# A change to a kernel

A Trainium2 kernel in raw Bass for eight cores. Each change is traced through the code before it is run; then its result is given, and at the end why.

## The inputs

From the reference program:

~~~python
D_MODEL = 1024
BATCH = 8
SEQ = 2048
DEPTH = 2
DEC_BATCH = 128
DEC_SEQ = 1
A_WIDTH = D_MODEL * 3 // 8
A_DK = 64
A_DV = 64
A_HEADS = A_WIDTH // A_DK
B_WIDTH = D_MODEL * 3 // 8
B_DV = 64
B_HEADS = B_WIDTH // B_DV
B_DK = B_DV // 2
B_QK = B_HEADS * B_DK
GLA_RANK = 16
GLA_TAU = 16.0
C_WIDTH = D_MODEL - A_WIDTH - B_WIDTH
C_GROUP = 16
C_GROUPS = C_WIDTH // C_GROUP
C_STATE = 64
MIX_WIDTH = A_WIDTH + B_WIDTH + C_WIDTH
CHUNK = 64
NORM_EPS = 1e-6
IN_SIZES = (A_WIDTH, A_WIDTH, A_WIDTH, A_WIDTH, B_QK, B_QK, B_WIDTH, B_WIDTH, GLA_RANK, C_WIDTH, C_WIDTH)
IN_TOTAL = sum(IN_SIZES)
def setup_inputs(seed: int = 0) -> dict:
    key = jax.random.key(seed)
    ks = jax.random.split(key, 32)
    f32 = jnp.float32
    def nrm(k, shape, scale):
        return jax.random.normal(k, shape, f32) * scale
    log_dt = jax.random.uniform(ks[20], (DEPTH, C_GROUPS), f32,
                                minval=math.log(1e-3), maxval=math.log(1e-1))
    a_im = math.pi * jnp.arange(C_STATE, dtype=f32)
    return {
        'x_prompt': nrm(ks[0], (BATCH, SEQ, D_MODEL), 1.0),
        'x_sample': nrm(ks[1], (DEC_BATCH, DEC_SEQ, D_MODEL), 1.0),
        'state_hgrn': nrm(ks[2], (DEPTH, DEC_BATCH, A_HEADS, A_DK, A_DV), 0.5),
        'state_gla': nrm(ks[3], (DEPTH, DEC_BATCH, B_HEADS, B_DK, B_DV), 1.0),
        'state_s5_re': nrm(ks[4], (DEPTH, DEC_BATCH, C_GROUPS, C_STATE), 0.5),
        'state_s5_im': nrm(ks[5], (DEPTH, DEC_BATCH, C_GROUPS, C_STATE), 0.5),
        'norm_g': 1.0 + nrm(ks[6], (DEPTH, D_MODEL), 0.02),
        'w_in': nrm(ks[7], (DEPTH, D_MODEL, IN_TOTAL), D_MODEL ** -0.5),
        'hg_lb_logits': nrm(ks[8], (DEPTH, A_WIDTH), 0.5),
        'hg_norm_g': 1.0 + nrm(ks[9], (DEPTH, A_WIDTH), 0.02),
        'gla_w2': nrm(ks[10], (DEPTH, GLA_RANK, B_QK), GLA_RANK ** -0.5),
        'gla_b2': nrm(ks[11], (DEPTH, B_QK), 0.01),
        'gla_norm_g': 1.0 + nrm(ks[12], (DEPTH, B_WIDTH), 0.02),
        's5_A_re': -0.5 + nrm(ks[13], (DEPTH, C_GROUPS, C_STATE), 0.01),
        's5_A_im': a_im + nrm(ks[14], (DEPTH, C_GROUPS, C_STATE), 0.01),
        's5_B_re': nrm(ks[15], (DEPTH, C_GROUPS, C_STATE, C_GROUP), (2 * C_GROUP) ** -0.5),
        's5_B_im': nrm(ks[16], (DEPTH, C_GROUPS, C_STATE, C_GROUP), (2 * C_GROUP) ** -0.5),
        's5_C_re': nrm(ks[17], (DEPTH, C_GROUPS, C_GROUP, C_STATE), C_STATE ** -0.5),
        's5_C_im': nrm(ks[18], (DEPTH, C_GROUPS, C_GROUP, C_STATE), C_STATE ** -0.5),
        's5_D': nrm(ks[19], (DEPTH, C_WIDTH), 1.0),
        's5_log_dt': log_dt,
        's5_w_glu': nrm(ks[21], (DEPTH, C_WIDTH, C_WIDTH), C_WIDTH ** -0.5),
        's5_b_glu': nrm(ks[22], (DEPTH, C_WIDTH), 0.01),
        'w_out': nrm(ks[23], (DEPTH, MIX_WIDTH, D_MODEL), MIX_WIDTH ** -0.5),
        'final_norm_g': 1.0 + nrm(ks[24], (D_MODEL,), 0.02),
    }
~~~

## The kernel

This version passes the check below. Parts that the changes do not touch are left out, as marked.

~~~python
import math
import numpy as np
import ml_dtypes
from contextlib import ExitStack
import concourse.bass as bass
import concourse.mybir as mybir
from concourse.bass_utils import run_bass_kernel_spmd
F32 = mybir.dt.float32
BF16 = mybir.dt.bfloat16
I32 = mybir.dt.int32
AF = mybir.ActivationFunctionType
ALU = mybir.AluOpType
AX = mybir.AxisListType
NCORES = 8
D = 1024
INT = 3216
EPS = 1e-6
NT = 16
NP = NT // 2
NL = 2
# ... lines 21 to 64 left out
def pair_at(p):
    for l in range(NL):
        if NP * l <= p - BUBBLE * l < NP * (l + 1):
            return p - BUBBLE * l
    return None
# ... lines 70 to 94 left out
def build():
    nc = bass.Bass("TRN2", target_bir_lowering=False, dynamic_dma_scratch_size=8192)
    es = ExitStack()
    with es:
        NTOK = NT * 128
        NTOT = NT * NL
# ... lines 101 to 108 left out
        xsm = din("xsm", [16, D])
# ... lines 110 to 132 left out
        y0s = dint("y0s", [16, D])
# ... lines 134 to 179 left out
        X = b16("X", [128, 2, 8, 64])
# ... lines 181 to 183 left out
        TT = f32("TT", [128, 2112])
        th = X[:, :, :, :].rearrange("p r q n -> p (r q n)").bitcast(F32)
# ... lines 186 to 198 left out
        sx_in, sxb, sx = TT[0:16, 0:1024], TT[0:16, 1024:1536].bitcast(BF16), TT[0:16, 1024:2048]
# ... lines 200 to 235 left out
        dve_s = Steps(s["dve_s"], ["xs", "hk", "gz", "gq", "R0", "R1", "x1", "x1b", "R2", "R3", "ys", "R4", "R5", "R6", "R7", "ms0", "R8", "R9",
                                   "R10", "R11", "ms1", "oc", "ob0", "ob1", "mix", "r0", "r1"])
# ... lines 238 to 241 left out
        TAIL = (NP, NP)
        def tensor_program(pe):
# ... lines 244 to 310 left out
            def blk_T(T, n):
                P, c, a = T // 2, T % 2, BANK["T"][n]
                weights_ready(P, 24)
                pe.wait_ge(*freed["A%d" % a])
                for k in range(8):
                    i = pe.matmul(A[a][:, :], lhsT=hT[P % 2][:, k, c * 128:(c + 1) * 128], rhs=win[:, k, C_IA + 512 * n:C_IA + 512 * n + 512],
                                  start=(k == 0), stop=(k == 7))
                i.then_inc(s["T%d" % n], 1)
                freed["A%d" % a] = s["T%de" % n], T + 1
            def lg(P):
                pe.wait_ge(s["GLe"], 2 * P + 2)
                pe.wait_ge(s["w2l"], 16 * (P // NP + 1))
                pe.wait_ge(*freed["M"])
                for b in range(2):
                    i = pe.matmul(M[0:96, b * 256:(b + 1) * 256], lhsT=w2s[96:112, b * 96:(b + 1) * 96], rhs=rbT[96:112, :],
                                  tile_position=(96, 0))
                i.then_inc(s["lg"], 1)
                freed["M"] = s["lgx"], P + 1
# ... lines 329 to 405 left out
            def mix_transposes(T):
                pe.wait_ge(s["mix"], T + 1)
                pe.wait_ge(*freed["M"])
                for k in range(6):
                    i = pe.transpose(bf(M)[:, k * 128:(k + 1) * 128], mixb[:, k * 128:(k + 1) * 128], ident)
                i.then_inc(s["mxT"], 1)
                freed["M"] = s["mxe"], T + 1
# ... lines 413 to 422 left out
            def s5_out(Q, kc):
                pe.wait_ge(s["X"], Q + 1)
# ... lines 425 to 427 left out
                for r in range(4):
# ... lines 429 to 432 left out
                    for half in range(2):
                        for ri in range(2):
                            i = pe.matmul(o[:, half * 64:half * 64 + 64], lhsT=Cm[:, ri, q, 1 + 4 * half:5 + 4 * half, :].rearrange("p k e -> p (k e)"),
                                          rhs=X[:, ri, q, :], start=False, stop=(half == 1 and ri == 1))
# ... lines 437 to 446 left out
            def out_proj(T, n):
                a = "A%d" % BANK["o"][n] if T % 2 else "R%d" % n
                if n == 0:
                    weights_ready(T // 2, 30)
                    pe.wait_ge(s["mxe"], T + 1)
                    pe.wait_ge(s["oc"], T // 4 + 1)
                pe.wait_ge(*freed[a])
                for k in range(8):
                    w = mixT[:, T % NMT, k, :] if k < 6 else oc[:, k - 6, (T % 4) * 128:(T % 4 + 1) * 128]
                    i = pe.matmul(OB(T, n), lhsT=w, rhs=wout[:, k, n * 512:(n + 1) * 512], start=(k == 0), stop=(k == 7))
                i.then_inc(s["o%d" % n], 1)
                freed[a] = s["r%d" % n], T + 1
# ... lines 459 to 519 left out
                    for k in range(2):
                        i = pe.matmul(S[:, kc * 16:(kc + 1) * 16], lhsT=wgl[:, k, kc * 128:(kc + 1) * 128], rhs=ygs[:, k, :],
                                      start=(k == 0), stop=(k == 1))
                i.then_inc(*pe_s.up("gl"))
                freed["S"] = act_s.at("th", l)
            def sample_out(l):
                pe.wait_ge(*dve_s.at("mix", l))
                pe.wait_ge(*freed["A0"])
                for k in range(6):
                    i = pe.transpose(bf(A[0])[:, k * 16:(k + 1) * 16], sgs[:, k * 128:(k + 1) * 128], ident[0:16, 0:16])
                i.then_inc(*pe_s.up("mT"))
                freed["A0"] = act_s.at("mT", l)
                pe.wait_ge(*act_s.at("mT", l))
                pe.wait_ge(*dve_s.at("oc", l))
                for n in (0, 1):
                    pe.wait_ge(*freed["A%d" % n])
                    for k in range(8):
                        i = pe.matmul(A[n][0:16, :], lhsT=mTs[:, k, :], rhs=wout[:, k, n * 512:(n + 1) * 512], start=(k == 0), stop=(k == 7))
                    i.then_inc(*pe_s.up("o%d" % n))
                    freed["A%d" % n] = dve_s.at("r%d" % n, l)
            pe.wait_ge(s["ld_c"], 48)
            for i in range(-2, LAST + 1):
                Pm2, Pm1, P0, P1, P2 = (pair_at(i + d) for d in (-2, -1, 0, 1, 2))
                Qi = P0 // 2 if P0 is not None and P0 % 2 else None
                Qo = Pm1 // 2 if Pm1 is not None and Pm1 % 2 else None
                G = [i - pos(NP * l) for l in range(NL)]
                if Qo is not None:
                    s5_out(Qo, 0)
                    s5_out(Qo, 1)
                if P0 is not None:
                    blk_T(2 * P0, 0)
# ... lines 551 to 569 stand in the diff
                    att_H(2 * P0 + 1)
                    k_transposes(2 * P0 + 1)
                if P2 is not None:
                    x_transposes(2 * P2)
                if P1 is not None:
                    blocks_FA(P1)
                if Qo is not None:
                    s5_glu(Qo, 0)
                if P0 is not None:
                    for n in range(3):
                        blk_T(2 * P0 + 1, n)
                    att_G(2 * P0 + 1)
                    state(2 * P0 + 1)
                if Qo is not None:
                    s5_glu(Qo, 1)
                for l in range(NL):
                    if G[l] == 4:
                        sample_s5(l)
                if P1 is not None:
# ... lines 589 to 600 stand in the diff
                    elif G[l] == 4:
                        sample_y(l)
# ... lines 603 to 611 stand in the diff
                    if G[l] == 2:
                        sample_in(l)
                    if G[l] == 0:
                        tables_B(l)
                        tables_T(l)
                    elif G[l] == TAIL[l]:
                        sample_out(l)
        def scalar_program(a):
            own = Own(s["act_own"])
            def act(out, in_, func, **kw):
                return a.activation(out=out, in_=in_, func=func, **kw)
            def silu_set():
                a.preload_act_table_set("silu_and_others")
            def lnexp_set():
                a.preload_act_table_set("natural_log_exp_and_others")
            def tables_lb(l):
                a.wait_ge(*dve_p.at("dl", l))
                act(hs[:, 0:3], hs[:, 0:3], AF.Tanh, scale=0.5)
                act(c1h[:, :], c1h[:, :], AF.Tanh, scale=0.5).then_inc(*act_p.up("th"))
                lnexp_set()
                act(pv(l, "ldt"), pv(l, "ldt"), AF.Exp).then_inc(*act_p.up("dt"))
                a.wait_ge(*dve_p.at("c", l))
                act(lnc[:, :], c1[:, :], AF.Ln).then_inc(*act_p.up("lnc"))
            def tables_sin(l):
                s1, s2, sm = S1_, S2_, SM[l]
                silu_set()
                a.wait_ge(*dve_p.at("grid", l))
                act(s1[:, 0:520], g1_, AF.Abs)
                act(s1[:, 592:664], s1[:, 520:592], AF.Abs).then_inc(*own.up())
                act(FI[:, :, :].rearrange("p q n -> p (q n)"), g1_, AF.Sin)
                act(sm[:, 168:240], s1[:, 520:592], AF.Sin)
# ... lines 643 to 658 left out
            def square_x(T):
                a.wait_ge(s["ldx"], 16 * (T + 1))
                a.wait_ge(s["xT"], T)
                a.wait_ge(s["sqy"], max(0, T - T % 2 - NT - 8))
                act(xs[:, :], xin[:, :], AF.Square, accum_out=rs_x[:, 0:1]).then_inc(s["sqx"], 1)
# ... lines 664 to 673 left out
            def move_G(P, n):
# ... lines 675 to 678 left out
                if n:
                    a.wait_ge(s["lg"], P)
                    i = act(rbT[96:112, :], b[96:112, 0:256], AF.Copy)
                i.then_inc(s["GLe"], 1)
            def move_k(T):
                a.wait_ge(s["kTr"], T + 1)
                a.wait_ge(s["st"], T)
                act(kt[:, :], bf(M)[:, 0:576], AF.Copy).then_inc(s["kt"], 1)
# ... lines 687 to 700 left out
            def move_T(T, n):
# ... lines 702 to 704 left out
                if T == NT:
# ... lines 706 to 709 left out
                elif n == 1:
                    a.wait_ge(s["mix"], max(0, T - 1))
# ... lines 712 to 717 left out
            def square_o(T):
                a.wait_ge(s["oG"], T + 1)
                a.wait_ge(s["mix"], T)
                act(m1[:, :].rearrange("p (a b) -> p a b", a=2), o3(), AF.Square).then_inc(s["osq"], 1)
            def move_mix(T):
                a.wait_ge(s["mxT"], T + 1)
                a.wait_ge(s["o1"], max(0, T - NMT + 1))
                if T in (4, NT):
                    a.wait_ge(*dve_p.at("Gp", T // NT))
                    a.wait_ge(*pool_p.at("Cm", T // NT))
                act(mixT[:, T % NMT, :, :].rearrange("p k t -> p (k t)"), bf(M)[:, 0:768], AF.Copy).then_inc(s["mxe"], 1)
            def log_g(P):
                a.wait_ge(s["lg"], P + 1)
# ... lines 731 to 770 left out
            def square_y(T, nx):
                a.wait_ge(s["r1"], T + 1)
                a.wait_ge(s["r0"], T + 1)
                a.wait_ge(s["fin"], max(0, T - NT - 1))
                a.wait_ge(s["xT"], nx)
                a.wait_ge(s["sqy"], T - NT)
                act(xs[:, :], xr[T % 2][:, :], AF.Square, accum_out=rs_f[:, T % 2, 0:1]).then_inc(s["sqy"], 1)
            def sample_sq(l):
                a.wait_ge(s["ld_xs"], 16 * (2 * l + 1))
                act(sxb, sx_in, AF.Square, accum_out=ssm[0:16, 0:1]).then_inc(*act_s.up("sq"))
            def sample_hT(l):
                a.wait_ge(*pe_s.at("xT", l))
                act(hTs[:, :, :].rearrange("p k t -> p (k t)"), bf(A[0])[:, 0:128], AF.Copy).then_inc(*act_s.up("hT"))
# ... lines 784 to 816 left out
            def sample_gelu(l):
                a.wait_ge(*dve_s.at("ys", l))
                act(ygs[:, :, :].rearrange("p k t -> p (k t)"), ysS.rearrange("p k t -> p (k t)"), AF.Gelu_apprx_tanh).then_inc(*act_s.up("yg"))
            def sample_tanh(l):
                a.wait_ge(*pe_s.at("gl", l))
                for kc in range(2):
                    i = act(thS[:, kc, :], S[:, kc * 16:(kc + 1) * 16], AF.Tanh, scale=0.5, bias=hbg[:, kc:kc + 1])
                i.then_inc(*act_s.up("th"))
            def sample_mT(l):
                a.wait_ge(*pe_s.at("mT", l))
                act(mTs[:, 0:6, :].rearrange("p k t -> p (k t)"), bf(A[0])[:, 0:96], AF.Copy).then_inc(*act_s.up("mT"))
            def sample_sq2(l):
                a.wait_ge(*dve_s.at("r1", l))
                act(TT[0:16, 0:512].bitcast(BF16), sx, AF.Square, accum_out=ssm[0:16, 0:1]).then_inc(s["ssq2"], 1)
            a.wait_ge(s["ld_c"], 48)
            for i in range(-2, LAST + 1):
                Pm2, Pm1, P0, P1, P2 = (pair_at(i + d) for d in (-2, -1, 0, 1, 2))
                Qo = Pm1 // 2 if Pm1 is not None and Pm1 % 2 else None
                G = [i - pos(NP * l) for l in range(NL)]
                if Qo is not None:
                    a.preload_act_table_set("gelu_apprx_tanh_and_others")
                    gelu(Qo, 0)
                    gelu(Qo, 1)
                    for l in range(NL):
                        if G[l] == 6:
                            sample_gelu(l)
                silu_set()
                if i == NP:
                    tables_lb(1)
                    silu_set()
# ... lines 847 to 857 stand in the diff
                    tables_lb(0)
                    silu_set()
                for l in range(NL):
                    if G[l] == 2:
                        sample_sq(l)
# ... lines 863 to 868 stand in the diff
                if P2 is not None:
                    move_hT(2 * P2)
                if P1 is not None:
                    tanh_f(P1, 0)
                    tanh_f(P1, 1)
                if Qo is not None:
                    tanh_glu(Qo, 0)
                if P0 is not None:
                    for n in range(3):
                        move_T(2 * P0 + 1, n)
                if Qo is not None:
                    tanh_glu(Qo, 1)
# ... lines 881 to 902 stand in the diff
                    tables_sin(0)
                lnexp_set()
# ... lines 905 to 910 stand in the diff
                    exps(P1)
                for l in range(NL):
                    if G[l] == 4:
                        sample_eG(l)
                if Pm2 is not None and Pm2 >= NP:
                    nx = NTOT if P2 is None else 2 * P2 + 2
                    square_y(2 * Pm2, nx)
                    square_y(2 * Pm2 + 1, nx)
                for l in range(NL):
                    if G[l] == 2:
                        silu_set()
                        sample_in(l)
                    if G[l] == 0:
                        move_tables(l)
                    elif G[l] == TAIL[l]:
                        sample_mT(l)
                        if l == NL - 1:
                            sample_sq2(l)
        def vector_program(v):
            own = Own(s["dve_own"])
            def serial(i):
                i.then_inc(*own.up())
                v.wait_ge(*own.now())
            def mul(out, x, y):
                return v.tensor_tensor(out=out, in0=x, in1=y, op=ALU.mult)
            def add(out, x, y):
                return v.tensor_tensor(out=out, in0=x, in1=y, op=ALU.add)
            def sub(out, x, y):
                return v.tensor_tensor(out=out, in0=x, in1=y, op=ALU.subtract)
            def scale(out, x, c):
# ... lines 941 to 1078 left out
            def scans(P):
# ... lines 1080 to 1082 left out
                serial(v.tensor_reduce(out=hs[:, :], in_=l3[:, :, 0:64], axis=AX.X, op=ALU.add))
# ... lines 1084 to 1086 left out
                serial(v.tensor_reduce(out=gs[:, :], in_=g3[:, :, 0:64], axis=AX.X, op=ALU.add))
# ... lines 1088 to 1100 left out
            def state_in(T):
# ... lines 1102 to 1105 left out
                if T % NT == 0:
# ... lines 1107 to 1145 left out
            def reduce_o(T):
                v.wait_ge(s["osq"], T + 1)
                v.wait_ge(s["rs"], T)
                v.tensor_reduce(out=rs_h[:, 0, :], in_=m1[:, :].rearrange("p (h v) -> p h v", h=12), axis=AX.X,
                                op=ALU.add).then_inc(s["ms"], 1)
            def mix(T):
                v.wait_ge(s["rs"], T + 1)
                v.wait_ge(s["mxT"], T)
                o4 = O[:, :].rearrange("p (a b) -> p a b", a=2)[:, :, 0:384].rearrange("p a (h v) -> p a h v", h=6)
                r3 = rs_h[:, 1, :].rearrange("p (a h) -> p a h", a=2)
                mul(m1[:, :].rearrange("p (a h v) -> p a h v", a=2, h=6), o4, bl(r3, 64)).then_inc(s["mx1"], 1)
                v.wait_ge(s["mx1"], T + 1)
                v.wait_ge(s["T2e"], T + 1)
                if T % NT == 0:
                    v.wait_ge(*pool_p.at("Cm", T // NT))
                mul(mixb[:, :], m1[:, :], sg[:, T % 2, :]).then_inc(s["mix"], 1)
            def s5_e(Q, ri):
# ... lines 1163 to 1165 left out
                if ri == 0:
                    if n == 0 and l:
                        v.wait_ge(s["ss_y"], 16)
                    elif n == 1:
                        v.wait_ge(s["scr"], 112 * (l + 1))
                    elif n > 1:
# ... lines 1172 to 1178 left out
            def s5_scan(Q):
# ... lines 1180 to 1198 left out
                sub(X[:, 0, :, :], TA[0].rearrange(q64, q=8), TB[0].rearrange(q64, q=8))
                add(X[:, 1, :, :], TA[1].rearrange(q64, q=8), TB[1].rearrange(q64, q=8)).then_inc(s["X"], 1)
# ... lines 1201 to 1218 left out
            def final(T):
                v.wait_ge(s["rsy"], T - NT + 1)
                serial(scale(rs_f[:, T % 2, 2:3], rs_f[:, T % 2, 1:2], D ** 0.5))
                stt(xr[T % 2][:, :], xr[T % 2][:, :], rs_f[:, T % 2, 2:3], gfr[:, :], ALU.mult, ALU.mult).then_inc(s["fin"], 1)
            def sample_xs(l):
                v.wait_ge(*pool_s.at("rstd", l))
                scale2(sxb, sx_in, ssm[0:16, 2:3], D ** 0.5).then_inc(*dve_s.up("xs"))
# ... lines 1226 to 1233 left out
            def sample_read(l, k):
# ... lines 1235 to 1237 left out
                v.tensor_reduce(out=o_, in_=KV[k % 2].rearrange("p (k v) -> p v k", k=8), axis=AX.X, op=ALU.add).then_inc(*dve_s.up("R%d" % k))
# ... lines 1239 to 1241 left out
                if part == (7, 3)[m]:
                    serial(mul(ob[:, 2, :], ob[:, m, :], ob[:, m, :]))
                    v.tensor_reduce(out=ssm[0:96, 3 + m:4 + m], in_=ob[:, 2, :], axis=AX.X, op=ALU.add).then_inc(*dve_s.up("ms%d" % m))
# ... lines 1245 to 1272 left out
            def sample_mix(l):
                v.wait_ge(s["ldo"], 32 * (l + 1))
                mul(sgs[:, :], so_, sgs[:, :]).then_inc(*dve_s.up("mix"))
            def sample_res(l):
                v.wait_ge(s["ld_xs"], 32 * (l + 1))
                for n in range(2):
                    v.wait_ge(*pe_s.at("o%d" % n, l))
                    x_ = sx[:, n * 512:(n + 1) * 512]
                    add(x_, x_, A[n][0:16, :]).then_inc(*dve_s.up("r%d" % n))
            def sample_final():
                v.wait_ge(s["rstd2"], 1)
                serial(scale(ssm[0:16, 7:8], ssm[0:16, 2:3], D ** 0.5))
                stt(sx, sx, ssm[0:16, 7:8], gfr[0:16, :], ALU.mult, ALU.mult).then_inc(s["yo"], 1)
            v.memset(zz[:, :], 0.0)
            v.memset(Cm[:, :, :, :, :].rearrange("p r q k e -> p (r q k e)"), 0.0).then_inc(s["init"], 1)
            v.memset(attH[64:128, :, :, 0:64], 0.0)
            v.memset(attG[64:128, :, :, 0:64], 0.0).then_inc(s["init"], 1)
            v.wait_ge(s["ld_c"], 48)
            v.wait_ge(s["init"], 2)
            for i in range(-2, LAST + 1):
                Pm2, Pm1, P0, P1 = (pair_at(i + d) for d in (-2, -1, 0, 1))
                Qi = P0 // 2 if P0 is not None and P0 % 2 else None
                Qo = Pm1 // 2 if Pm1 is not None and Pm1 % 2 else None
                G = [i - pos(NP * l) for l in range(NL)]
                if i == -2:
                    tables_lb(0)
                    tables_bias(0)
                    tables_EF(0)
                    scale_win(0, 0)
                    tables_F(0)
                    scale_win(0, 1)
                    tables_B(0)
# ... lines 1305 to 1316 stand in the diff
                    elif G[l] == 5:
                        sample_read(l, 5)
                    elif G[l] == 7:
                        sample_read(l, 11)
                if P0 is not None:
                    mask_H(2 * P0)
                if Qi is not None:
                    s5_e(Qi, 0)
                if P0 is not None:
                    mask_G(2 * P0)
                    state_out(2 * P0)
                if Qi is not None:
                    s5_e(Qi, 1)
                for l in range(NL):
                    if G[l] == 0 and l:
                        tables_G(l, 0)
                    if G[l] == 4:
                        sample_read(l, 0)
                    elif G[l] == 6:
                        sample_read(l, 6)
                if P0 is not None:
                    state_in(2 * P0 + 1)
                    mask_H(2 * P0 + 1)
                    reduce_o(2 * P0)
                for l in range(NL):
                    if G[l] == 0:
                        tables_G(l, 4)
                    elif G[l] == 4:
                        sample_read(l, 1)
                    elif G[l] == 6:
# ... lines 1347 to 1349 left out
                if P0 is not None:
                    mask_G(2 * P0 + 1)
                    state_out(2 * P0 + 1)
                    mix(2 * P0)
# ... lines 1354 to 1361 left out
                for l in range(NL):
                    if G[l] == 2:
                        sample_xs(l)
                    elif G[l] == 4:
                        sample_s5(l)
                        sample_read(l, 2)
                    elif G[l] == 6:
                        sample_read(l, 8)
                if Qi is not None:
                    s5_scan(Qi)
                if Pm2 is not None:
                    residual(2 * Pm2)
                for l in range(NL):
                    if G[l] == 4:
                        sample_read(l, 3)
                    elif G[l] == 6:
                        sample_read(l, 9)
                if P1 is not None:
                    scans(P1)
                for l in range(NL):
                    if G[l] == 4:
                        sample_ys(l)
                if Pm2 is not None:
                    residual(2 * Pm2 + 1)
                if i == NP:
                    tables_B(1)
                for l in range(NL):
                    if G[l] == 4:
                        sample_read(l, 4)
                    elif G[l] == 6:
# ... lines 1392 to 1398 stand in the diff
                for l in range(NL):
                    g = G[l]
                    if g == 3:
                        sample_keys(l)
                    elif g == 7:
                        sample_gate(l)
                        for m in range(2):
                            sample_norm(l, m)
                    elif g == TAIL[l]:
                        sample_mix(l)
                        sample_res(l)
                        if l == NL - 1:
                            sample_final()
                if i == 0:
                    scale_wout(0)
                if i == NP - 1:
                    scale_win(1, 0)
                    scale_win(1, 1)
                if i == NP + 2:
                    scale_wout(1)
        def gpsimd_program(p):
            own = Own(s["pool_own"])
            def serial(i):
                i.then_inc(*own.up())
                p.wait_ge(*own.now())
            def power(out, x, n):
                r, c = x.shape
                serial(p.tensor_scalar(out=x, in0=x, scalar1=n * EPS, scalar2=None, op0=ALU.add))
                return p.tensor_tensor(out=out, in0=x, in1=mhalf[0:r, 0:c], op=ALU.pow)
            def weights_in(l, c):
                p.wait_ge(s[("FA", "ZU", "T2")[c]], NT * l)
                if l:
                    p.wait_ge(*pe_s.at("UC", l - 1))
                c0_, c1_ = CHUNKS[c]
                for h in range(2):
                    p.dma_start(out=win[:, 4 * h:4 * h + 4, c0_:c1_], in_=w_in[l, :, 4 * h:4 * h + 4, c0_:c1_]).then_inc(s["win%d" % c], 16)
            def weights_out(l):
                p.wait_ge(s["o1"], NT * l)
                if l:
                    p.wait_ge(*pe_s.at("o1", l - 1))
                for h in range(2):
                    p.dma_start(out=wout[:, 4 * h:4 * h + 4, :], in_=w_out[l, :, 4 * h:4 * h + 4, :]).then_inc(s["wout"], 16)
            def weights_gate(l):
                p.wait_ge(s["lg"], NP * l)
                if l:
                    p.wait_ge(*pe_s.at("z", l - 1))
                p.dma_start(out=w2s[96:112, :], in_=w2[l, :, :]).then_inc(s["w2l"], 16)
            def weights_glu(l):
                p.wait_ge(s["gl"], 8 * l)
                if l:
                    p.wait_ge(*pe_s.at("gl", l - 1))
                p.dma_start(out=wgl[:, :, :].rearrange("p k e -> p (k e)"), in_=wglu[l, :, :]).then_inc(s["wgll"], 16)
            def tables_C(l):
# ... lines 1452 to 1457 stand in the diff
                Cr, Ci = (pv(l, n).rearrange("p (q c) -> p q c", q=8) for n in ("Cr", "Ci"))
                a_, b_ = (t.rearrange(k16, k=3, q=8) for t in PT)
                sh = [128, 3, 8, 16]
                for k0 in (0, 3, 6):
                    for ri, (Pa, Xa, Pb, Xb) in enumerate(((Pr3, Cr, ni3, Ci), (nr3, Ci, ni3, Cr))):
                        p.tensor_tensor(out=a_, in0=Pa[:, k0:k0 + 3, :].unsqueeze(3).broadcast_to(sh), in1=Xa.unsqueeze(1).broadcast_to(sh),
                                        op=ALU.mult)
                        serial(p.tensor_tensor(out=b_, in0=Pb[:, k0:k0 + 3, :].unsqueeze(3).broadcast_to(sh),
                                               in1=Xb.unsqueeze(1).broadcast_to(sh), op=ALU.mult))
                        for h in range(2):
                            p_ = slice(64 * h, 64 * h + 64)
                            i = p.tensor_tensor(out=Cm[p_, ri, :, k0:k0 + 3, 16 * h:16 * h + 16].rearrange("p q k c -> p k q c"), in0=a_[p_], in1=b_[p_], op=ALU.add)
                        if (k0, ri) != (6, 1):
                            serial(i)
                i.then_inc(*pool_p.up("Cm"))
                p.wait_ge(*pool_p.at("Cm", l))
            def sample_state(l, k):
                m, part = SST[k]
                b = (bhH, bhG)[m]
                q_, v_, k_ = (1, 2, 3) if m == 0 else (1, 3, 2)
                S0 = TT[0:96, (k % 3) * 512:(k % 3 + 1) * 512]
                S03, K3 = (x.rearrange("p (k v) -> p k v", k=8) for x in (S0, KV[k % 2]))
                ks = slice(part * 8, part * 8 + 8)
                if k == 0:
                    p.wait_ge(*dve_s.at("gq", l))
                if k == 8:
                    p.wait_ge(*act_s.at("eG", l))
                if k > 1:
                    p.wait_ge(*dve_s.at("R%d" % (k - 2), l))
                if k % 6 == 0:
                    p.wait_ge(s["X"], 4 * l + 2 + k // 6)
# ... lines 1489 to 1503 left out
            def rstd_y(T):
                p.wait_ge(s["sqy"], T - NT + 1)
# ... lines 1506 to 1514 left out
            for i in range(-2, LAST + 1):
                Pm2, P0, P2 = (pair_at(i + d) for d in (-2, 0, 2))
# ... lines 1517 to 1531 left out
                if P2 is not None:
                    scale_x(2 * P2)
                for l in range(NL):
# ... lines 1535 to 1537 left out
                    elif G[l] in (4, 6):
# ... lines 1539 to 1544 left out
                if P2 is not None:
                    scale_x(2 * P2 + 1)
# ... lines 1547 to 1557 left out
                if i == NP:
                    p.wait_ge(s["ss_y"], 16)
# ... lines 1560 to 1562 left out
                if Pm2 is not None and Pm2 >= NP:
                    rstd_y(2 * Pm2)
                    rstd_y(2 * Pm2 + 1)
                for l in range(NL):
# ... lines 1567 to 1570 left out
                    elif G[l] == TAIL[l] and l == NL - 1:
# ... lines 1572 to 1574 left out
        def sync_program(sp):
# ... lines 1576 to 1579 left out
            def x_load(T):
                l = T // NT
                sp.wait_ge(s["xs"], T)
                if l:
                    sp.wait_ge(s["sty%d" % (T % 2)], 16 * ((T - NT) // 2 + 1))
                sp.dma_start(out=xin[:, :], in_=(y0 if l else xp)[(T % NT) * 128:(T % NT + 1) * 128, :]).then_inc(s["ldx"], 16)
            def r_load(T):
                l = T // NT
                sp.wait_ge(s["sty%d" % (T % 2)], 16 * (T // 2))
                sp.dma_start(out=xr[T % 2][:, :], in_=(y0 if l else xp)[(T % NT) * 128:(T % NT + 1) * 128, :]).then_inc(
                    s["ldr%d" % (T % 2)], 16)
            def y_store(T):
                if T >= NT:
                    sp.wait_ge(s["fin"], T - NT + 1)
                    dst = yp
                else:
                    sp.wait_ge(s["r1"], T + 1)
                    sp.wait_ge(s["r0"], T + 1)
                    dst = y0
                sp.dma_start(out=dst[(T % NT) * 128:(T % NT + 1) * 128, :], in_=xr[T % 2][:, :]).then_inc(s["sty%d" % (T % 2)], 16)
# ... lines 1600 to 1627 left out
                        sp.dma_start(out=yg[32 * r:32 * r + 32, :, :].rearrange("p k (h t n) -> p t (k h) n", h=2, t=4)[:, t],
                                     in_=y4[32 * t:32 * t + 32, r, :, :].rearrange("p k x -> p (k x)")).then_inc(s["y4"], 16)
            def state_load(l, k):
                m, part = SST[k]
                sp.wait_ge(s["X"], 4 * l + (2 if k < 6 else 3))
                if k > 2:
                    sp.wait_ge(*pool_s.at("P%d" % (k - 3), l))
                sp.wait_ge(s["stq%d" % (k % 3)], 16 * (4 * l + k // 3))
                sp.dma_start(out=TT[0:96, (k % 3) * 512:(k % 3 + 1) * 512],
                             in_=(st_hg, st_gl)[m][l, :, part * 512:(part + 1) * 512]).then_inc(s["ldq%d" % (k % 3)], 16)
            def state_store(l, k):
                m, part = SST[k]
                sp.wait_ge(*pool_s.at("S%d" % k, l))
                sp.dma_start(out=(hgs, gls)[m][l, :, part * 512:(part + 1) * 512],
                             in_=TT[0:96, (k % 3) * 512:(k % 3 + 1) * 512]).then_inc(s["stq%d" % (k % 3)], 16)
            def head_out(l, m):
                sp.wait_ge(*dve_s.at("ob%d" % m, l))
                sp.dma_start(out=scr_o[m, :, :], in_=ob[:, m, :]).then_inc(s["so"], 16)
            def head_in(l, m):
                sp.wait_ge(s["so"], 32 * (l + 1))
                sp.dma_start(out=so_[:, m * 384:(m + 1) * 384], in_=scr_o[m].rearrange("(b h) v -> b (h v)", h=6)).then_inc(s["ldo"], 16)
            sp.dma_start(out=cb[:, :], in_=cb_d[:, :]).then_inc(s["ld_c"], 16)
            sp.dma_start(out=cf[:, :], in_=cf_d[:, :]).then_inc(s["ld_c"], 16)
            sp.dma_start(out=ng[:, :], in_=normg[:, :]).then_inc(s["ld_c"], 16)
            params(0)
            for i in range(-2, LAST + 1):
                Pm2, Pm1, P0, P1, P2 = (pair_at(i + d) for d in (-2, -1, 0, 1, 2))
                G = [i - pos(NP * l) for l in range(NL)]
                if P2 is not None:
                    x_load(2 * P2)
                if i == NP - 1:
# ... lines 1659 to 1674 stand in the diff
                        sp.dma_start(out=sx, in_=(y0s if l else xsm)[:, :]).then_inc(s["ld_xs"], 16)
                for l in range(NL):
                    if G[l] in (4, 6):
                        state_store(l, 3 * G[l] - 12)
                        state_load(l, 3 * G[l] - 9)
                if P2 is not None:
                    x_load(2 * P2 + 1)
                for l in range(NL):
                    if G[l] in (4, 6):
                        for k in range(3 * G[l] - 11, 3 * G[l] - 9):
                            state_store(l, k)
# ... lines 1686 to 1696 stand in the diff
                            state_store(l, k)
                        if G[l] == 4:
                            sp.wait_ge(*dve_s.at("x1", l))
                            sp.dma_start(out=xfs[l, :, :], in_=x1[:, :, :, :].rearrange("p r q b -> p (r q b)")).then_inc(s["st_xs"], 16)
                    elif G[l] in (3, 5):
                        for k in range(3):
                            state_load(l, k + 3 * (G[l] - 3))
                    elif G[l] == 7:
                        head_out(l, 0)
                        head_out(l, 1)
                    elif G[l] == TAIL[l]:
                        if l == 0:
                            sp.wait_ge(*dve_s.at("r1", l))
                            sp.dma_start(out=y0s[:, :], in_=sx).then_inc(s["ss_y"], 16)
                        else:
                            sp.wait_ge(s["yo"], 1)
                            sp.dma_start(out=ysm[:, :], in_=sx).then_inc(s["ss_y"], 16)
                if P0 is not None and P0 % NP == NP - 1:
                    l = P0 // NP
                    sp.wait_ge(s["Sfin"], l + 1)
                    sp.dma_start(out=hgp[l].rearrange("(j a) k v -> (a k) j v", a=2), in_=SH[:, :, :]).then_inc(s["st_S"], 16)
# ... lines 1718 to 1723 stand in the diff
                sp.wait_ge(s["stq%d" % j], 16 * 4 * NL)
            sp.wait_ge(s["st_S"], 32 * NL)
            sp.wait_ge(s["st_xf"], 16 * NL)
            sp.wait_ge(s["st_xs"], 16 * NL)
            sp.wait_ge(s["ss_y"], 32)
        sync_program(nc.sync)
        gpsimd_program(nc.gpsimd)
        scalar_program(nc.scalar)
        vector_program(nc.vector)
        tensor_program(nc.tensor)
    return nc
_NC_CACHE = {}
def kernel(**inp):
    return kernel_impl(inp)
def states(x):
    b, n = x.shape[0], x.shape[-1]
    return x.reshape(b, 8, 2, 64, n).transpose(0, 2, 3, 1, 4).reshape(b, 128, 8, n)
def kernel_impl(inp):
    f32 = np.float32
    g = lambda k: np.ascontiguousarray(np.asarray(inp[k], dtype=f32))
    cf, cb = make_consts()
    if "nc" not in _NC_CACHE:
        _NC_CACHE["nc"] = build()
    nc = _NC_CACHE["nc"]
    x_prompt, x_sample = g("x_prompt"), g("x_sample")
    shg, sgl, sre, sim = g("state_hgrn"), g("state_gla"), g("state_s5_re"), g("state_s5_im")
    w_in = np.ascontiguousarray(g("w_in")[:, :, COLS].reshape(2, 8, 128, INT).transpose(0, 2, 1, 3))
    w_out = np.ascontiguousarray(g("w_out").reshape(2, 8, 128, D).transpose(0, 2, 1, 3))
    par = np.zeros((2, 128, NPAR), f32)
    def put(name, x, rows=128):
# ... lines 1754 to 1779 left out
    for c in range(NCORES):
# ... lines 1781 to 1783 left out
        m["xsm"] = np.ascontiguousarray(x_sample[sl, 0, :])
# ... lines 1785 to 1791 left out
    y_prompt = np.stack([R[c]["yp"] for c in range(NCORES)], 0).reshape(8, NT * 128, D)
# ... lines 1793 to 1803 left out
~~~

## The check

Each version is built for the chip and then run in the instruction-level simulator with its race detector on. The run must end, and the outputs must be finite and agree with the reference within bounds. A version can fail by a data race, a semaphore race, a deadlock, NaN or inf, wrong values, a read of memory that it has not written, or a refusal by the build. The simulator fills memory that was never written with NaN and refuses most reads of bytes that still belong to an earlier tile. The race detector takes semaphore waits and drains, with what follows from them, as order. Queue order serves between TensorE's matmuls and transposes, except in the row-tile case below; on another engine it does not order a compute instruction's write after an earlier compute instruction's read, whatever the distance. It also counts as data races, when nothing orders them, two engines on one PSUM bank and 32-partition quadrant, reads included; two matmuls from different row tiles of one tiling mode into one bank and quadrant; and two Pool instructions in which different Q7 cores both read or both write the same 16 partitions, the cores being counted from each operand's start partition. A wait on an engine's compute instruction covers its earlier compute instructions. Most reads of SBUF or PSUM bytes last written under another tensor's name are refused, padding included.

## Change 1, to the kernel above

~~~diff
--- before.py
+++ after.py
@@ -551,19 +551,18 @@
                     blk_T(2 * P0, 1)
                 if Qi is not None:
                     s5_in(Qi, 0)
-                if Pm1 is not None:
-                    mix_transposes(2 * Pm1 + 1)
                 if P0 is not None:
-                    blk_T(2 * P0, 2)
                     att_H(2 * P0)
                     k_transposes(2 * P0)
-                if P0 is not None:
+                    blk_T(2 * P0, 2)
                     att_G(2 * P0)
                     state(2 * P0)
                 if Qi is not None:
                     s5_in(Qi, 1)
                 if P1 is not None:
                     blocks_G(P1)
+                if Pm1 is not None:
+                    mix_transposes(2 * Pm1 + 1)
                 if P0 is not None:
                     out_H(2 * P0)
                     out_G(2 * P0)
@@ -589,12 +588,11 @@
                     blocks_QA(P1)
                 if P1 is not None:
                     blocks_ZU(P1)
+                if P1 is not None:
+                    lg(P1)
                 if P0 is not None:
-                    mix_transposes(2 * P0)
                     out_H(2 * P0 + 1)
                     out_G(2 * P0 + 1)
-                if P1 is not None:
-                    lg(P1)
                 for l in range(NL):
                     if G[l] == 2:
                         sample_x(l)
@@ -603,9 +601,13 @@
                     elif G[l] == 6:
                         sample_glu(l)
                 if Pm2 is not None:
-                    for c in range(2):
-                        for n in range(2):
-                            out_proj(2 * Pm2 + c, n)
+                    for n in range(2):
+                        out_proj(2 * Pm2, n)
+                if P0 is not None:
+                    mix_transposes(2 * P0)
+                if Pm2 is not None:
+                    for n in range(2):
+                        out_proj(2 * Pm2 + 1, n)
                 if P2 is not None:
                     x_transposes(2 * P2 + 1)
                 for l in range(NL):
@@ -847,11 +849,9 @@
                 if P0 is not None:
                     move_T(2 * P0, 0)
                     move_T(2 * P0, 1)
-                if Pm1 is not None:
-                    move_mix(2 * Pm1 + 1)
                 if P0 is not None:
+                    move_k(2 * P0)
                     move_T(2 * P0, 2)
-                    move_k(2 * P0)
                 if P2 is not None:
                     square_x(2 * P2)
                 if i == -2:
@@ -863,6 +863,8 @@
                 if P1 is not None:
                     move_G(P1, 0)
                     move_G(P1, 1)
+                if Pm1 is not None:
+                    move_mix(2 * Pm1 + 1)
                 if P0 is not None:
                     square_o(2 * P0)
                     move_k(2 * P0 + 1)
@@ -881,22 +883,16 @@
                 if i == NP:
                     tables_sin(1)
                     silu_set()
+                if P2 is not None:
+                    square_x(2 * P2 + 1)
                 if P1 is not None:
                     silu_q(P1, 0)
                     silu_q(P1, 1)
                 if P1 is not None:
                     move_ZU(P1, 0)
                     move_ZU(P1, 1)
-                if P0 is not None:
-                    move_mix(2 * P0)
-                if P0 is not None:
-                    square_o(2 * P0 + 1)
-                if P2 is not None:
-                    square_x(2 * P2 + 1)
-                for l in range(NL):
-                    if G[l] == 2:
-                        sample_hT(l)
-                    elif G[l] == 6:
+                for l in range(NL):
+                    if G[l] == 6:
                         sample_tanh(l)
                 if i == -2:
                     move_hT(2 * P2 + 1)
@@ -905,6 +901,12 @@
                 if P1 is not None:
                     log_f(P1)
                     log_g(P1)
+                if P0 is not None:
+                    move_mix(2 * P0)
+                    square_o(2 * P0 + 1)
+                for l in range(NL):
+                    if G[l] == 2:
+                        sample_hT(l)
                 if P2 is not None and i > -2:
                     move_hT(2 * P2 + 1)
                 if P1 is not None:
@@ -1305,12 +1307,16 @@
                 if i == -1:
                     scale_win(0, 2)
                     tables_G(0, 0)
+                if Pm1 is not None and P0 is None:
+                    mix(2 * Pm1 + 1)
                 if i == NP:
                     tables_lb(1)
                     tables_EF(1)
                 if P0 is not None:
                     qk_tilde(P0)
                     state_in(2 * P0)
+                if Pm1 is not None and P0 is not None:
+                    mix(2 * Pm1 + 1)
                 for l in range(NL):
                     if G[l] == 1:
                         tables_D(l)
@@ -1392,7 +1398,6 @@
                         sample_read(l, 10)
                 if P0 is not None:
                     reduce_o(2 * P0 + 1)
-                    mix(2 * P0 + 1)
                 if Pm2 is not None and Pm2 >= NP:
                     final(2 * Pm2)
                     final(2 * Pm2 + 1)
@@ -1452,6 +1457,7 @@
                 k8, k16 = "p (k q) -> p k q", "p (k q c) -> p k q c"
                 p.wait_ge(*dve_p.at("pow", l))
                 p.wait_ge(s["yq"], 8 * l)
+                p.wait_ge(s["mxT"], NT * l)
                 sm = SM[l]
                 Pr3, Pi3 = sm[:, 96:168].rearrange(k8, k=9), sm[:, 168:240].rearrange(k8, k=9)
                 nr3, ni3 = sm[:, 240:312].rearrange(k8, k=9), sm[:, 312:384].rearrange(k8, k=9)
@@ -1659,16 +1665,15 @@
                     params(1)
                 if Pm1 is not None and Pm1 % 2:
                     y_back(Pm1 // 2)
+                Pm3 = pair_at(i - 3)
+                if Pm3 is not None:
+                    y_store(2 * Pm3)
+                    y_store(2 * Pm3 + 1)
                 if Pm2 is not None:
                     r_load(2 * Pm2)
                     r_load(2 * Pm2 + 1)
                 for l in range(NL):
-                    if G[l] == 2:
-                        sp.wait_ge(s["X"], 4 * l + 1)
-                        if l:
-                            sp.wait_ge(s["ss_y"], 16)
-                        sp.dma_start(out=sx_in, in_=(y0s if l else xsm)[:, :]).then_inc(s["ld_xs"], 16)
-                    elif G[l] == TAIL[l]:
+                    if G[l] == TAIL[l]:
                         sp.wait_ge(s["X"], 4 * l + 4)
                         head_in(l, 0)
                         head_in(l, 1)
@@ -1686,11 +1691,13 @@
                             state_load(l, k + 3)
                 if P1 is not None and P1 % 2:
                     u_out(P1 // 2)
-                if Pm2 is not None:
-                    y_store(2 * Pm2)
-                    y_store(2 * Pm2 + 1)
-                for l in range(NL):
-                    if G[l] == 2:
+                for l in range(NL):
+                    if G[l] == 1:
+                        sp.wait_ge(s["X"], 4 * l + 1)
+                        if l:
+                            sp.wait_ge(s["ss_y"], 16)
+                        sp.dma_start(out=sx_in, in_=(y0s if l else xsm)[:, :]).then_inc(s["ld_xs"], 16)
+                    elif G[l] == 2:
                         sample_out(l)
                     elif G[l] in (4, 6):
                         for k in range(3 * G[l] - 9, 3 * G[l] - 6):
@@ -1718,6 +1725,8 @@
                     sp.dma_start(out=glp[l].rearrange("(b a) k v -> (a k) b v", a=3), in_=SG[:, :, :]).then_inc(s["st_S"], 16)
                     sp.wait_ge(s["cw"], 4 * l + 4)
                     sp.dma_start(out=xfp[l, :, :], in_=cw[:, :, :].rearrange("p r q -> p (r q)")).then_inc(s["st_xf"], 16)
+            y_store(NTOT - 2)
+            y_store(NTOT - 1)
             for j in range(2):
                 sp.wait_ge(s["sty%d" % j], 16 * NTOT // 2)
             for j in range(3):
~~~

### Trace

1. Hunks in diff order.
 - PE, front of trip: `mix_transposes(2 * Pm1 + 1)` moves behind `blocks_G(P1)`; `blk_T(2 * P0, 2)` moves behind `k_transposes(2 * P0)` (bank M, A banks, mixb).
 - PE, middle: `lg(P1)` moves ahead of `out_H(2 * P0 + 1)`, and `mix_transposes(2 * P0)` leaves that place.
 - PE, tail: `mix_transposes(2 * P0)` now sits between the two `out_proj` tokens.
 - ACT: `move_k(2 * P0)` before `move_T(2 * P0, 2)`; `move_mix(2 * Pm1 + 1)` after `move_G`.
 - ACT: `square_x(2 * P2 + 1)` earlier; `move_mix(2 * P0)`, `square_o(2 * P0 + 1)`, `sample_hT` after `log_g`.
 - DVE: `mix(2 * P0 + 1)` becomes `mix(2 * Pm1 + 1)` in the next trip, with two places by P0.
 - Pool: `tables_C` gains `p.wait_ge(s["mxT"], NT * l)`.
 - SP: stores one trip later (`Pm3`), the last two after the loop; the sx load moves from G==2 to G==1.

2. Bank M on PE. Of the fills that ACT evacuates, the new order in a trip is k(2P0), mix(2P0-1), k(2P0+1), lg(P1), mix(2P0). `freed["M"]` is rewritten in program order, so each writer waits for its real predecessor: `lg` leaves `s["lgx"], P + 1`, which the following `mix_transposes` takes; `mix_transposes` leaves `s["mxe"], T + 1`. ACT evacuates in the order move_k(2P0), move_mix(2P0-1), move_k(2P0+1), log_g, move_mix(2P0): the same sequence. No inversion there.

3. Counts of mix. DVE runs mix(0) in trip 0, mix(1) then mix(2) in trip 1, ..., mix(15) in trip 8. `mxT` and `mxe` also rise in token order 0, 1, 2. The two guards, `P0 is None` and `P0 is not None`, are exclusive, so no token is doubled. At trip 0, Pm1 is None. In the last layer mix(31) runs in the trip with Pm1 = 15 and P0 None. All 32 occur.

4. Can mix(2P0-1), now behind `state_in(2 * P0)`, leave a buffer unprotected? m1 is overwritten by `square_o(2P0)`, which has `a.wait_ge(s["mix"], T)`. The `rs_h` second half is read by mix(2P0-1); that mix stands before `reduce_o(2P0)` on DVE, and the next `rs` follows that reduction's `ms`, which covers earlier DVE work. sg has two slots: move_T(2P0+1, 1) waits `mix` >= 2P0, meaning mix(2P0-1) finished. For move_T(2P0, 1) the need is mix >= 2P0-1, met in the previous trip. mixb has `v.wait_ge(s["mxT"], T)`. The T == NT branch is left out, yet its slot 0 reader mix(14) did not move.

5. Is there a cycle through ACT in a middle trip? PE: att_H, k_transposes(2P0), blk_T 2. ACT: move_T 0, 1, move_k, move_T 2. These match, since move_k needs only `kTr` and the earlier `st`. PE's mix_transposes(2P0-1) needs DVE's mix, whose `rs`, `T2e` and `mxT` are all from the previous trip. move_mix follows move_G, and blocks_G precedes the transposes on PE. The order is consistent.

6. The tail of that trip: out_H(2P0+1) can wait for O until mix(2P0), which needs square_o(2P0), earlier on ACT. log_g needs `lg`, issued before it. move_mix(2P0) needs mix_transposes(2P0), which waits `lgx`; then comes square_o(2P0+1). At G==2, sample_x fills A[0] and `sample_hT` empties it after move_mix(2P0). Could an out_proj before mix_transposes(2P0) wait on A0? `a = "A%d" % BANK["o"][n] if T % 2 else "R%d" % n` gives the even token R0 and R1; only the odd token, behind the transposes, takes A banks. That closes the dangerous cycle.

7. The early `square_x(2 * P2 + 1)` waits `ldx`, and `xT` from x_transposes(2P2), which PE issues before blocks_FA. Its load in SP stands behind y_back, y_store(Pm3), r_load and, at G 4 or 6, state_store of k=0 or 6. y_store(Pm3) needs `fin` or `r1` from trip i-1. square_y(i-1) precedes all of ACT trip i. state_store(0) needs Pool's first sample_state, with `gq` from G==3. State 6 wants R4 from G==4, and X >= 4l+3 from G==5. None of these needs ACT work behind square_x.

8. Stores. Pair 0 is stored at trip 3; r_load(2) there waits sty0 >= 16 and follows that store in SP. Across a layer, x_load(16+2j) comes at trip 6+BUBBLE+j, after the store of token 2j at trip j+3. Only one store per parity is pending when r_load waits its full count, so counts do not mix. The pair 15 would have Pm3 at pos(15)+3; LAST is left out, but the natural end pos(15)+2 (last out_proj) makes the two explicit stores exactly the missing ones. The total 16*16 per parity equals `16 * NTOT // 2`.

9. sx load at G==1. It waits X >= 4l+1, from `s5_scan` of Q=4l, executed by DVE in that same trip. Does SP then hold back something the scan needs? At G==1 SP's loads and any u_out of that trip precede this wait; Qi's u_out came one trip earlier. DVE reaches s5_scan without later SP work. For l=1, ss_y 16 comes from TAIL of layer 0 at trip 8. Bytes: sx_in is TT[0:16, 0:1024]; the printed TT users are S5 work ending with X and samples starting from G==2. Whether `scans` uses TT is left out. ld_xs counts 16, 32, 48, 64 in the same order.

10. `tables_C(1)` waits mxT >= 16, from mix_transposes(15) in PE trip 8. mix(15) comes before `tables_lb(1)` on DVE, hence before `pow`, so the wait cannot starve DVE. Pool must have done rs(15) earlier, because the old mix(15) also preceded these tables. `yq` >= 8 already required s5_out of trip 8 on PE; only blocks_G(P1) may lie between, and its x comes from an earlier trip. The wait protects a scratch apparently laid over mixb, whose last reader moved; layer 1's mix(16) has the Cm wait.

11. Table sets: moves after `lnexp_set()` use Copy and Square. square_y already ran in that place with Square, so those functions are available there.

12. Weighing. No cycle and no unguarded reuse appears in the printed lines. The riskiest new access is the later read of mixb by mix_transposes(15) against Pool's layer 1 tables, closed by the added `mxT` wait; next is sx written at G==1, closed by the X wait as far as lines are printed. The forecast is a pass, with residual risk in hidden aliases at the layer boundary.

Verdict before the run: it passes the check (chance of passing: 79 in 100).

### Result

The version passed the check.

## Why change 1 passed

A near version deadlocked:

~~~text
DeadlockException: Deadlock detected!
simulate(): machine quiescent with 5 timeline(s) still parked — deadlock:
  Core 0: ACT waits for PE, PE waits for ACT.
  Core 0: ACT is stuck at I-1757 (EventSemaphore, just before kernel.py:621): lg (Sem147) is 1 and must be >= 2. PE I-6875 (Matmult, kernel.py:325) would add 1, but comes 2 instructions after I-6873, where PE is stuck; 14 more instructions would add to it.
  Core 0: PE is stuck at I-6873 (EventSemaphore, just before kernel.py:325): mxe (Sem201) is 0 and must be >= 1. ACT I-1765 (Activation, kernel.py:621) would add 1, but comes 8 instructions after I-1757, where ACT is stuck; 31 more instructions would add to it.
[cut]
~~~

From that version to this one:

~~~diff
--- before.py
+++ after.py
@@ -589,10 +589,9 @@
                 if P1 is not None:
                     blocks_ZU(P1)
+                if P1 is not None:
+                    lg(P1)
                 if P0 is not None:
-                    mix_transposes(2 * P0)
                     out_H(2 * P0 + 1)
                     out_G(2 * P0 + 1)
-                if P1 is not None:
-                    lg(P1)
                 for l in range(NL):
                     if G[l] == 2:
@@ -603,7 +602,11 @@
                         sample_glu(l)
                 if Pm2 is not None:
-                    for c in range(2):
-                        for n in range(2):
-                            out_proj(2 * Pm2 + c, n)
+                    for n in range(2):
+                        out_proj(2 * Pm2, n)
+                if P0 is not None:
+                    mix_transposes(2 * P0)
+                if Pm2 is not None:
+                    for n in range(2):
+                        out_proj(2 * Pm2 + 1, n)
                 if P2 is not None:
                     x_transposes(2 * P2 + 1)
@@ -1305,4 +1308,6 @@
                     scale_win(0, 2)
                     tables_G(0, 0)
+                if Pm1 is not None and P0 is None:
+                    mix(2 * Pm1 + 1)
                 if i == NP:
                     tables_lb(1)
@@ -1311,5 +1316,5 @@
                     qk_tilde(P0)
                     state_in(2 * P0)
-                if Pm1 is not None:
+                if Pm1 is not None and P0 is not None:
                     mix(2 * Pm1 + 1)
                 for l in range(NL):
@@ -1453,4 +1458,5 @@
                 p.wait_ge(*dve_p.at("pow", l))
                 p.wait_ge(s["yq"], 8 * l)
+                p.wait_ge(s["mxT"], NT * l)
                 sm = SM[l]
                 Pr3, Pi3 = sm[:, 96:168].rearrange(k8, k=9), sm[:, 168:240].rearrange(k8, k=9)
~~~

The easiest place to break is bank M at the end of a trip. ScalarE now runs `log_g(P1)` before `move_mix(2 * P0)`. TensorE must therefore fill M for `lg(P1)` before `mix_transposes(2 * P0)`, because each filler executes `pe.wait_ge(*freed["M"])` on the previous filler's evacuation.

The near version kept `mix_transposes(2 * P0)` first. In trip 0 that left `freed["M"] = s["mxe"], T + 1`, so 1, and `lg(1)` waited for it at I-6873. ScalarE would raise `mxe` in `move_mix(0)` at I-1765, but stood at I-1757, where `log_g(1)` waits `a.wait_ge(s["lg"], P + 1)`, so 2. I-6875, two instructions past the stuck wait, would have supplied it. Each waited for the other, as the message says. The rule comes from the code's waits and each queue's program order.

Here `lg(P1)` is issued first and leaves `s["lgx"], P + 1`. `mix_transposes(2 * P0)` takes that and so follows `lg(P1)` on TensorE, as `move_mix(2 * P0)` follows `log_g(P1)` on ScalarE. The transposes also stand before the odd token's `out_proj`, the only one of the two that takes A banks, which later ScalarE work may have to free. The kernel before the change was safe because both engines ran mix before lg.

On a chip. No chip run of this version is shown, and a pass in the simulator leaves that open.

The trace in hindsight. The forecast was right. Step 2 decided it by matching the fills of M that ScalarE evacuates to their evacuations, and step 6 followed the `lgx` chain to its end.

Step 7's list before the odd `x_load` is incomplete: at G 4 `state_load(l, 3 * G[l] - 9)`, k = 3, also stands ahead, as does `params(1)` at `i == NP - 1`, and in a TAIL trip `head_in` and the `sx` load do too, if the unprinted BUBBLE leaves a P2 there. In step 11 `square_y` shows only Square after `lnexp_set()`; Copy rests on the cheap functions that the Trainium skill puts in every table set.

Step 10's "comes before `tables_lb(1)`" needs P0 None at trip 8, which rests on the unprinted BUBBLE, and its scratch over mixb is a guess, since `PT` is left out. Steps 8 and 9 lean on the unseen LAST and TT users. The pass settles these doubts for the checker, except that it does not show what `PT` lies over.

To carry over. When evacuations of a shared PSUM bank are reordered on one engine, list the fills on TensorE and the evacuations in program order for one trip and check that both give the same sequence.
